# A change to a kernel

A Trainium2 kernel in raw Bass. Each change is traced through the code before it is run; then its result is given, and at the end why.

## The inputs

From the reference program:

~~~python
D_MODEL = 1024
BATCH = 1
SEQ = 1024
DEPTH = 1
D_MIX = 2 * D_MODEL
D_POOL = D_MIX // 2
D_MLSTM = D_MIX - D_POOL
POOL_WINDOWS = (2, 4, 8, 16)
N_POOL_GROUPS = len(POOL_WINDOWS)
POOL_GROUP_DIM = D_POOL // N_POOL_GROUPS
N_HEADS = 4
HEAD_DIM = D_MLSTM // N_HEADS
QKV_BLOCK = 4
N_QKV_BLOCKS = D_MLSTM // QKV_BLOCK
CONV_WIDTH = 5
CHUNK = 128
N_DIRS = 2
EPS = 1e-6
NEG_INF = -1e30
D_MIX_2 = D_MODEL
HEAD_DIM_2 = 64
W_A = D_MIX_2 // 4
W_B = D_MIX_2 // 4
W_C = D_MIX_2 - W_A - W_B
N_HEADS_A = W_A // HEAD_DIM_2
N_Q_HEADS = W_C // HEAD_DIM_2
GQA_GROUP = 4
N_KV_HEADS = N_Q_HEADS // GQA_GROUP
KV_W = N_KV_HEADS * HEAD_DIM_2
CONV_WIDTH_2 = 31
CONV_PAD = CONV_WIDTH_2 // 2
WINDOW = 128
BLOCK = 128
N_BUCKETS = 32
MAX_DISTANCE = 128
LN_EPS = 1e-5
NEG_INF_2 = -1e30
DEEPNORM_ALPHA = (2 * DEPTH) ** 0.25
DEEPNORM_BETA = (8 * DEPTH) ** -0.25
SPLITS = (W_A, W_A, W_A,
          W_B, W_B, W_B,
          W_C, KV_W, KV_W, W_C)
_drawn_inputs = setup_inputs
def setup_inputs(seed=0):
    out = dict(first_inputs(seed))
    for name, value in second_inputs(seed + 1).items():
        if name != "x":
            out[name + "_2"] = value
    return out
def setup_inputs(seed=0):
    import zlib
    import numpy as np
    out = dict(_drawn_inputs(seed))
    spreads = {}
    factors = {'conv_b': 3.953,
     'ln_in_b_2': 2.77,
     'gmlp_ln_g_2': 8.0,
     'gmlp_ln_b_2': 53.043,
     'b_spatial_2': 6.273,
     'conv_b_2': 8.0,
     'conv_ln_g_2': 8.0,
     'conv_ln_b_2': 39.963,
     'attn_sink_2': 64.0,
     'rel_bias_2': 5.475,
     'post_ln_b_2': 2.737}
    for name, (base, spread) in spreads.items():
        noise = np.random.default_rng([zlib.crc32(name.encode()), seed]).standard_normal(out[name].shape)
        drawn = base * np.exp(spread * noise) if base else spread * noise
        out[name] = __import__('jax').numpy.asarray(drawn.astype(out[name].dtype))
    for name, factor in factors.items():
        out[name] = (out[name] * factor).astype(out[name].dtype)
    return out
~~~

## The kernel

This version passes the check below. Parts that the changes do not touch are left out, as marked.

~~~python
from contextlib import ExitStack
import numpy as np
import concourse.bass as bass
from concourse import mybir
F32 = mybir.dt.float32
F32R = mybir.dt.float32r
ALU = mybir.AluOpType
ACT = mybir.ActivationFunctionType
AX_X = mybir.AxisListType.X
P = 128
S = 1024
D = 1024
NT = S // P
KT = D // P
HALF = 512
# ... lines 16 to 21 left out
XPAD = S + 2 * PAD
# ... lines 23 to 30 left out
GPAD = S + 2 * PAD2
HD2 = 64
ALPHA = 2.0 ** 0.25
RELS = 512
BAND = 3 * P
# ... lines 36 to 47 left out
def shape_constants():
# ... lines 49 to 54 left out
    for g, w in enumerate(WINDOWS):
        left = (w - 1) // 2
        right = w - 1 - left
        t = np.concatenate([np.arange(8), np.arange(S - 8, S)])
        count = np.minimum(t + right, S - 1) - np.maximum(t - left, 0) + 1
# ... lines 60 to 82 left out
def build(nc, I, out):
# ... lines 84 to 123 left out
    smz_d = nc.dram_tensor("smz", [P, KT, S], F32).ap()
# ... lines 125 to 130 left out
    with ctx:
        def sb(name, shape, dt=F32):
            return ctx.enter_context(nc.sbuf_tensor(name, shape, dt))
        def region(kb4, *groups):
            found = []
            for group in groups:
                with ExitStack() as tmp:
                    found += [tmp.enter_context(nc.sbuf_tensor(n, s, t)) for n, s, t in group]
            sb(f"pad_{groups[0][0][0]}", [P, kb4])
            return found
        def sem(name):
            return ctx.enter_context(nc.semaphore(name))
        wraw = sb("wraw", [P, KT, CW])
# ... lines 144 to 150 stand in the diff
             ("kt0", [P, NT, HD], F32), ("kt1", [P, NT, HD], F32),
             ("v0", [P, NT, AUG], F32), ("v1", [P, NT, AUG], F32),
             ("ST0", [P, NT, P], F32), ("ST1", [P, NT, P], F32), ("Wb", [P, 2, P], F32),
             ("yt1", [P, HALF], F32), ("tmpj", [P, 2, AUG], F32),
             ("smzb", [P, HALF], F32)],
# ... lines 156 to 168 stand in the diff
        cn = Q[:, 3, :].rearrange("p (t c) -> p t c", t=NT)
        gated = [Q[:, q, :].rearrange("p (m s) -> p m s", m=2) for q in range(3)]
        cacc = gated[2]
        def y2(j, part):
            if j < 4:
                return y2a[:, (j + 2) % 4, part, :]
            return (y2b, y2c)[j // 2 - 2][:, j % 2, part, :]
        (_k, vrow, vrow2, junk, relst, hot,
         px, pta, ptb, sz, yr, pw, pwhi, pwlo,
         hst,
         cva, mzs, _m, wgx, gx, gr, ga, wkx, kx, ak,
         hc0, Pm, kwb, bdh, Amat, hc1, Cst, tmpi, yt0, gs, nM, cols,
         rif, rl, rb, r4, rz, rp, rpc, rms8, rn,
         _y, gob, lgb, lbb, sqj,
         kA, kB, vt, qT2, rbias, sp, pT,
         _a, wsr, wsT, sg, bb, bsb,
         pog, pob) = region(
# ... lines 186 to 188 left out
            [("px", [P, 2, XPAD], F32), ("pta", [P, XPAD], F32), ("ptb", [P, XPAD], F32),
             ("sz", [P, 2, S], F32), ("yr", [P, 2, HALF], F32), ("pw", [P, 2, CW], F32),
             ("pwhi", [P, 2, CW], F32R), ("pwlo", [P, 2, CW], F32R)],
            [("hst", [P, NT, HALF], F32)],
            [("cva", [P, 2, S], F32), ("mzs", [P, 2, HALF], F32), ("_m", [P, KT, P], F32),
# ... lines 194 to 205 left out
            [("kA", [P, S], F32), ("kB", [P, S], F32), ("vt", [P, NT, P], F32), ("qT2", [P, 2, S], F32),
             ("rbias", [P, 4, BAND], F32), ("sp", [P, 2, 2, SPW], F32), ("pT", [P, 2, BAND], F32)],
            [("_a", [P, 5 * S], F32), ("wsr", [P, 4, P], F32), ("wsT", [P, 4, P], F32), ("sg", [P, 2, HALF], F32),
# ... lines 209 to 211 left out
        hcs, tmps = (hc0, hc1), (tmpi, tmpj)
        gsum = cva[:, 0, :]
        yts = (yt0, yt1)
# ... lines 215 to 240 left out
        bank = [ctx.enter_context(nc.psum_tensor(f"bank{i}", [P, 512], F32)) for i in range(4)]
        wide = [ctx.enter_context(nc.psum_tensor(f"wide{m}", [P, S], F32)) for m in range(2)]
        bank += [wide[i // 2][:, i % 2 * 512:(i % 2 + 1) * 512] for i in range(4)]
        names = (
# ... lines 245 to 249 left out
            "t_intra t_h t_x2 t_sp t_cv t_vt t_sc t_pt t_pv "
            "v_chain v_vec v_xn v_ulo v_px v_yr v_ylo v_hp v_ga v_glu v_conv v_gs v_r v_rif v_cols v_hw v_C "
            "v_tot v_h v_hn v_y1 v_h2 v_lnv v_nmr v_xh v_x2lo v_bnv v_ln2 v_ug v_sp v_yab v_cv2 v_s v_rc "
            "v_o v_cg v_pT v_y2lo v_r2 v_gain v_out "
            "a_rel a_ss a_sd a_uhi a_px a_mixhi a_sz a_yhi a_um a_c a_mz a_gsum a_r a_hq a_st a_W a_tmp a_t1 "
            "a_ymhi a_ss2 a_x2hi a_q a_av a_wsT a_glu a_k a_f a_cs "
            "a_p a_pT a_cg a_y2hi a_vt a_out "
# ... lines 257 to 269 left out
        GATE_MUL = {16 * h + m + 2: 4 * (h - 1) + i for h in range(1, NH) for m, i in TURN.items()}
        GATE_LOW = {16 * h + m + 3: 4 * (h - 1) + i for h in range(1, NH) for m, i in TURN.items()}
        def feature_tile(w, i):
            return (i % 2, i // 2) if w in (W_POOL, W_BA, W_BB, W_Q1) else (i // 2, i % 2)
        def head_quarter(n):
            return (2 * (n // 4) + n % 2, n % 4 // 2) if n >= 12 else (n // 2, n % 2)
        def yt_last(i):
            return hc0[:, 2 * i:2 * i + 2, :].rearrange("p a b -> p (a b)")
        def smz_last(i):
            return v0[:, :, :].rearrange("p a b -> p (a b)")[:, i * HALF:(i + 1) * HALF]
        def pair(x):
            g, n, p = x // 16, x % 16 // 2, x % 2
            lo = max(0, n - 1)
            return g, n, p, lo, min(NT, n + 2) - lo
# ... lines 284 to 290 stand in the diff
            if n < 8:
                j, hf = n // 2, n % 2
                return gated[1 if j < 2 else 2][:, j % 2, hf * HALF:(hf + 1) * HALF], j, hf
            g, hf, p, _ = piece(n - 8)
            return gated[g][:, p, hf * HALF:(hf + 1) * HALF], 4 + 2 * g + p, hf
        @block.sync
        def _(sp_):
            def wt(w):
                name, c, layout = plan[w]
                if w >= 1:
                    sp_.wait_ge(s["w_lo"], w)
                if layout == "o":
                    k = c // 2 * HALF
                    sp_.dma_start(wraw[:, :, :].rearrange("p (k b) n -> p k (b n)", b=2), sources[name][k:k + HALF, :].rearrange("(k p) n -> p k n", p=P)
# ... lines 305 to 412 left out
            def gate_rows(n):
                dst = smzb[:, :] if n < 12 else smz_last(n - 12)
# ... lines 415 to 417 left out
            def load_h2(t):
                sp_.dma_start(h2[:, t:t + 2, :], hpool_d[:, t:t + 2, :]).then_inc(s[f"l_h{t // 2}"], 16)
# ... lines 420 to 445 left out
            for t in range(NT):
# ... lines 447 to 449 left out
                sp_.dma_start(res_d[:, t, :], h2[:, t, :]).then_inc(s["o_sp0" if t < 3 else "o_sp1"], 16)
# ... lines 451 to 464 left out
            def biases(g, p):
                for i in (2 * p, 2 * p + 1):
                    band = bass.AP(rel_t, (4 * g + i) * P * RELS + P - 1, [[RELS - 1, P], [1, BAND]])
# ... lines 468 to 475 left out
            for p in range(2):
                sp_.wait_ge(s["v_s"], 30 + 2 * p)
# ... lines 478 to 500 left out
        def _(g_):
# ... lines 502 to 514 left out
            g_.memset(px[:, :, PAD + S:XPAD], 0.0).then_inc(s["g_init"], 1)
# ... lines 516 to 559 left out
            def gate_mul(n):
# ... lines 561 to 563 left out
                g_.tensor_tensor(y, y, smzb[:, :], ALU.mult).then_inc(s["g_ymul"], 1)
            def gate_low(n):
# ... lines 566 to 569 left out
                g_.tensor_tensor(ym_lo[:, j, sl], y, ym_hi[:, j, sl].bitcast(F32), ALU.subtract
                                 ).then_inc(s["g_ymlo"], 1)
            def units(h):
                g_.wait_ge(s["a_hq"], 12 * h + 8)
                g_.wait_ge(s["v_cols"], 1)
                for n in range(16 * h, 16 * h + 16):
# ... lines 576 to 581 left out
                    g_.tensor_tensor(Pm[:, n % 2, :], STs[h % 2][:, ck, :], Wb[:, n % 2, :], ALU.mult
# ... lines 583 to 605 left out
            def gain(t, half):
# ... lines 607 to 609 left out
                g_.tensor_tensor(h2[:, t, sl], h2[:, t, sl], gob[:, sl], ALU.mult).then_inc(s["g_gob"], 1)
# ... lines 611 to 619 left out
            g_.memset(glu[:, :, 0:PAD2], 0.0).then_inc(s["g_init"], 1)
            g_.memset(glu[:, :, PAD2 + S:GPAD], 0.0).then_inc(s["g_init"], 1)
# ... lines 622 to 638 left out
            def sinks(x):
                g, _, p, _, _ = pair(x)
                g_.tensor_copy(sp[:, x % 2, :, BAND], nsink[:, 4 * g + 2 * p:4 * g + 2 * p + 2]
                               ).then_inc(s["g_sk"], 1)
            def scale_p(x):
                g, _, _, _, nb = pair(x)
                g_.wait_ge(s["v_rc"], x + 1)
                for i in range(2):
                    row = sp[:, x % 2, i, BAND - nb * P:BAND]
# ... lines 648 to 671 left out
        def _(pe):
            last = {}
            def take(b, name, value):
                if b in last:
                    pe.wait_ge(s[last[b][0]], last[b][1])
                last[b] = (name, value)
                bank_of[name, value] = b
                return bank[b]
            ring, ring_n = [0, 0], [4]
            def ring_g(name, value):
                b = ring[0] % ring_n[0]
                ring[0] += 1
                return take(b, name, value)
            def ring_x(name, value):
                b = 4 + ring[1] % 4
                ring[1] += 1
                return take(b, name, value)
# ... lines 689 to 693 left out
            def group(w, i, hi, lo, name, value, ks=range(KT), ps=None, whole=True, part=0, parts=1):
# ... lines 695 to 705 left out
                for k in ks:
                    if k >= nk:
                        break
                    if layout == "f":
                        mt, nh = feature_tile(w, i)
                        c, t = slice(mt * P, (mt + 1) * P), slice(nh * HALF, (nh + 1) * HALF)
                        mm = three(ps[:, :], ((wh[:, k, c], wl[:, k, c]), (hi[:, k, t], lo[:, k, t])), k, KT)
                    elif layout == "o":
                        j, t = plan[w][1] // 2 * 4 + k, slice(i * P, (i + 1) * P)
                        mm = three(ps[:, :], ((hi(j)[:, t], lo(j)[:, t]), (wh[:, k, :], wl[:, k, :])),
                                   part * nk + k, parts * nk)
                    else:
                        c, t = slice(0, CW), slice(i * P, (i + 1) * P)
                        mm = three(ps[:, 0:CW],
                                   ((hi[:, k, t], lo[:, k, t]), (wh[:, k, c], wl[:, k, c])), k, KT)
# ... lines 721 to 725 left out
            ps = take(7, "v_vec", 1)
            pe.transpose(ps[:, 0:8], vrow[0:8, :], cst[0:8, C_ID:C_ID + 8]).then_inc(s["t_vec"], 1)
            for t in range(4):
                pe.wait_ge(s["v_xn"], t + 1)
                for j in range(KT - 1):
                    ps = bank[j] if t else take(j, "v_ulo", j + 1)
# ... lines 732 to 734 left out
            ps = take(7, "v_ulo", 8)
# ... lines 736 to 744 left out
            for k in range(KT):
# ... lines 746 to 750 left out
                group(0, 0, u_hi, u_lo, "a_px", 1, ks=range(k, k + 1), ps=ps, whole=False)
            group(0, 1, u_hi, u_lo, "a_px", 2)
# ... lines 753 to 756 left out
            for k in range(KT):
                pe.wait_ge(s["v_ulo"], KT + k + 1)
                group(0, 2, u_hi, u_lo, "a_px", 3, ks=range(k, k + 1), ps=ps)
                if k + 3 < KT:
                    turn_x(k + 3)
            for g in range(4):
                for i in range(0 if g else 3, 4):
                    group(2 * g, i, u_hi, u_lo, "a_px", 4 * g + i + 1)
# ... lines 765 to 773 left out
                for i in range(4):
                    group(2 * g + 1, i, u_hi, u_lo, "a_sz", 4 * g + i + 1)
# ... lines 776 to 784 left out
            pool_lo = lambda j: yp_lo[:, j, :]
# ... lines 786 to 793 left out
            for i in range(4):
                group(W_MX, i, u_hi, u_lo, "a_um", i + 1)
            for n in range(3):
                for i in range(4):
                    group(W_MX + n + 1, i, u_hi, u_lo, "a_um", 4 * n + 4 + i + 1)
            for i in range(4):
                group(W_MZ, i, u_hi, u_lo, "a_mz", i + 1)
# ... lines 801 to 803 left out
            for nh in range(2):
                ps = ring_x("a_gsum", nh + 1)
                for j in range(16):
                    q = 32 * (j % 4)
                    src = cc if j < KT else um
# ... lines 809 to 811 left out
            for i in range(4):
                group(W_MZ + 1, i, u_hi, u_lo, "a_mz", 4 + i + 1)
# ... lines 814 to 820 left out
            for i in range(4):
                group(W_MZ + 2, i, u_hi, u_lo, "a_mz", 8 + i + 1)
# ... lines 823 to 829 left out
            for i in range(4):
                group(W_MZ + 3, i, u_hi, u_lo, "a_mz", 12 + i + 1)
            turns, free = [0], [1, 5, 2, 6, 3, 7]
            def fill(name, value):
                turns[0] += 1
                return take(free[turns[0] % len(free)], name, value)
            def headwise(h, i):
                n, i = i // 4, i % 4
                if n == 0:
# ... lines 839 to 842 left out
                    mm = pe.matmul(ps[:, :], Amat[:, 2 * h + m, :], cc[:, 2 * h + m, nh * HALF:(nh + 1) * HALF],
                                   start=True, stop=True)
                else:
# ... lines 846 to 848 left out
                    for b in range(4):
                        t, m = 2 * i + b // 2, b % 2
                        tt = slice(t * P, (t + 1) * P)
                        if n == 1:
                            mm = pe.transpose(ps[:, b * P:(b + 1) * P], cc[:, 2 * h + m, tt], idn)
# ... lines 854 to 857 left out
            def scores(h, b):
                pe.wait_ge(s["a_hq"], 12 * h + 4)
                ps = fill("a_st", 2 * h + b + 1)
                for i in range(4):
                    t = slice((4 * b + i) * P, (4 * b + i + 1) * P)
                    for k in range(2):
                        mm = pe.matmul(ps[:, i * P:(i + 1) * P], cc[:, 2 * h + k, t], qTs[h % 2][:, k, t],
# ... lines 865 to 878 left out
            def units(h):
# ... lines 880 to 882 left out
                for n in range(16 * h, 16 * h + 16):
                    _, p, d, ck, r = unit(n)
                    if p:
                        i = upd_of(h, p - 1, d)
                        pe.wait_ge(s["v_C"], 2 * i + 2)
                        ps = take(0, "a_tmp", i + 1)
# ... lines 889 to 892 left out
                    if h + 1 < NH:
                        for i in FILL.get(n % 16, ()):
# ... lines 895 to 898 left out
                    ps = take(4 + n % 4, "v_h", n + 1)
                    pe.matmul(ps[:, 0:AUG], Pm[:, n % 2, :], v[:, ck, :], start=True, stop=True
                              ).then_inc(s["t_intra"], 1)
                    if p < NT - 1:
                        m = upd_of(h, p, d)
                        pe.wait_ge(s["g_kw"], m + 1)
                        for k in range(2):
                            ps = take(2 + k, "v_C", 2 * m + k + 1)
# ... lines 907 to 917 left out
            ps = take(6, "v_cols", 1)
# ... lines 919 to 926 left out
            m_lo = lambda j: ym_lo[:, j, :]
            pe.wait_ge(s["g_ymlo"], 8)
            for i, (c, t) in enumerate(out_order()[:8]):
                group(W_OM, t, m_hi, m_lo, "v_h2", i + 1)
                for q in {2: (0, 1), 3: (2, 3)}.get(i, ()):
# ... lines 932 to 935 left out
            def turn_x2(n):
# ... lines 937 to 939 left out
                for i in range(4):
                    mm = pe.transpose(ps[:, i * P:(i + 1) * P], h2[:, 4 * hf + i, j * P:(j + 1) * P], idn)
                mm.then_inc(s["t_x2"], 1)
            begun = {}
            for i, (c, t) in enumerate(PAIR):
# ... lines 945 to 948 left out
                for n in {12: (0, 1, 2, 3), 14: (4, 5), 15: (6, 7)}.get(i, ()):
                    turn_x2(n)
            ps = ring_g("a_glu", 1)
            for k in range(KT):
                pe.wait_ge(s["v_x2lo"], k + 1)
                group(W_BA, 0, x2_hi, x2_lo, "a_glu", 1, ks=range(k, k + 1), ps=ps)
            for w, i in X2_GROUPS[1:4]:
                n = x2_count(W_2 + w, i)
                group(W_2 + w, i, x2_hi, x2_lo, "a_glu", n)
# ... lines 958 to 960 left out
            for k in range(KT):
                pe.wait_ge(s["v_x2lo"], KT + k + 1)
                group(W_BA, 2, x2_hi, x2_lo, "a_glu", 5, ks=range(k, k + 1), ps=ps)
                if k + 11 < 16:
                    turn_x2(k + 11)
            for w, i in X2_GROUPS[5:]:
                n = x2_count(W_2 + w, i)
                group(W_2 + w, i, x2_hi, x2_lo, "a_glu", n)
# ... lines 969 to 971 left out
            for i in range(NT):
                group(W_AV, i, x2_hi, x2_lo, "a_av", i + 1)
            pe.wait_ge(s["l_rows2"], 80)
            ps = take(3, "a_wsT", 1)
# ... lines 976 to 978 left out
            for i in range(4):
                group(W_KV, i, x2_hi, x2_lo, "a_k" if i < 2 else "a_vt", i % 2 + 1)
            for i in range(4):
                group(W_Q0, i, x2_hi, x2_lo, "a_q", i + 1)
                if i < 2:
                    pe.wait_ge(s["a_vt"], 2)
                    ps = take(3, "a_vt", 3 + i)
# ... lines 986 to 989 left out
                if i == 2:
                    pe.wait_ge(s["a_wsT"], 1)
                    ps = take(3, "v_sp", 2)
# ... lines 993 to 996 left out
            for i in range(4):
                group(W_AU, i, x2_hi, x2_lo, "a_f", i + 1)
            for i in range(4):
                group(W_AG, i, x2_hi, x2_lo, "a_f", 4 + i + 1)
            pe.wait_ge(s["v_ln2"], NT)
            for n in range(4):
                m, hf = n // 2, n % 2
                ps = take(4 + n, "v_sp", n + 3)
# ... lines 1005 to 1011 left out
            for i in range(4):
                group(W_CG0, i, x2_hi, x2_lo, "a_f", 8 + i + 1)
                if i == 1:
                    pe.wait_ge(s["v_cv2"], 2 * TAPS2)
                    for b in range(4):
                        ps = take(4 + b, "v_ln2", NT + 2 * b + 2)
                        for k in range(4):
                            t, m = 2 * b + k // 2, k % 2
                            mm = pe.transpose(ps[:, k * P:(k + 1) * P], cacc[:, m, t * P:(t + 1) * P], idn)
                        mm.then_inc(s["t_cv"], 1)
            def pair_scores(x):
                g, n, p, lo, nb = pair(x)
                if x in (0, 1, 16, 17, 24, 25):
                    pe.wait_ge(s["a_q"], {0: 4, 1: 4, 16: 5, 17: 6, 24: 7, 25: 8}[x])
# ... lines 1026 to 1032 stand in the diff
                _, _, _, _, nb = pair(x)
                for i in range(2):
                    pe.wait_ge(s["g_nm"], 2 * x + i + 1)
                    ps = take(4 + i, ("a_pT", "v_pT")[i], x + 1)
                    for b in range(nb):
                        mm = pe.transpose(ps[:, b * P:(b + 1) * P],
                                          sp[:, x % 2, i, BAND - (nb - b) * P:BAND - (nb - b - 1) * P], idn)
# ... lines 1040 to 1052 stand in the diff
                if n < 4:
                    w, i, name, value, hi, lo = W_CG1, n, "v_cg", n + 1, x2_hi, x2_lo
                elif n < 8:
                    w, i, name, value, hi, lo = W_Q1, n - 4, "a_q", n + 1, x2_hi, x2_lo
                else:
                    w, i, name, value, hi, lo = W_O2 + (n - 8) // NT, n % NT, "v_r2", n - 7, y2_hi, y2_lo
                if ks[0] == 0:
                    side_bank[n] = take(b, name, value)
                group(w, i, hi, lo, name, value, ks=ks, ps=side_bank[n])
            side_bank = {}
            y2_hi = lambda j: y2(j, 0)
            y2_lo = lambda j: y2(j, 1)
            pe.wait_ge(s["l_kB"], 32)
            pe.wait_ge(s["a_vt"], 4)
            for i in range(2):
                group(W_BG, i, x2_hi, x2_lo, "a_f", 13 + i, ps=take(2 + i, "a_f", 13 + i))
            pe.wait_ge(s["v_ln2"], 2 * NT)
            for n in range(4):
                m, hf = n // 2, n % 2
                ps = take(4 + n, "a_cs", n + 1)
                for k in range(4):
                    mm = pe.transpose(ps[:, k * P:(k + 1) * P], cn[:, 4 * hf + k, m * P:(m + 1) * P], idn)
                mm.then_inc(s["t_cv"], 1)
            for i in range(2, 4):
                group(W_BG, i, x2_hi, x2_lo, "a_f", 13 + i, ps=take(i, "a_f", 13 + i))
            pair_scores(0)
# ... lines 1079 to 1097 stand in the diff
                    pe.wait_ge(s["v_y2lo"], 14)
                if t >= 4:
                    pe.wait_ge(s["v_y2lo"], 16)
# ... lines 1101 to 1108 stand in the diff
        @block.vector
        def _(ve):
            count = [0]
            def mark(ins):
                count[0] += 1
                ins.then_inc(s["v_chain"], 1)
            def chain(ins):
                count[0] += 1
                ins.then_inc(s["v_chain"], 1)
                ve.wait_ge(s["v_chain"], count[0])
            def scale_x(t):
                ve.wait_ge(s["a_sd"], t + 2)
                chain(ve.reciprocal(rs[:, t:t + 1], sd[:, t:t + 1]))
                ve.tensor_scalar(xr[:, t, :], xr[:, t, :], rs[:, t:t + 1], None, ALU.mult
                                 ).then_inc(s["v_xn"], 1)
            def low_u(n):
# ... lines 1125 to 1128 left out
                ve.scalar_tensor_tensor(u_lo[:, j, sl], ps[:, :], VT[:, V_G + j:V_G + j + 1],
                                        u_hi[:, j, sl].bitcast(F32), ALU.mult, ALU.subtract
# ... lines 1131 to 1148 left out
            for g in range(4):
                w = WINDOWS[g]
                left = (w - 1) // 2
                for m in range(2):
# ... lines 1153 to 1160 left out
                    tot = src[:, PAD - left:PAD - left + S]
                    e = C_EDGE + 16 * g
                    chain(ve.tensor_tensor(tot[:, 0:8], tot[:, 0:8], cst[:, e:e + 8], ALU.mult))
                    chain(ve.tensor_tensor(tot[:, S - 8:S], tot[:, S - 8:S], cst[:, e + 8:e + 16], ALU.mult))
                    ve.scalar_tensor_tensor(px[:, m, PAD:PAD + S], tot, 1.0 / w, px[:, m, PAD:PAD + S],
# ... lines 1166 to 1170 left out
                for m in range(2):
                    ve.wait_ge(s["a_mixhi"], 3 * g + m + 2)
                    ve.tensor_tensor(pxlo[:, m, :], px[:, m, PAD:PAD + S], pxhi[:, m, :].bitcast(F32), ALU.subtract
                                     ).then_inc(s["v_px"], 1)
                ve.wait_ge(s["a_sz"], 4 * g + 4)
                for i in range(5):
# ... lines 1177 to 1184 left out
                    if i:
# ... lines 1186 to 1189 left out
                        ve.tensor_tensor(yp_lo[:, 2 * g + dt, sl], yr[:, n % 2, :],
# ... lines 1191 to 1236 left out
            for j in range(KT):
# ... lines 1238 to 1244 left out
                for q in (0, 1, 3, 4):
                    sh = q - mid
                    a0, a1 = max(0, -sh), S - max(0, sh)
# ... lines 1248 to 1321 left out
            def mix_y(h, i):
# ... lines 1323 to 1336 left out
                ve.scalar_tensor_tensor(y, cc[:, jt, nh * HALF:(nh + 1) * HALF], VT[:, V_SK + jt:V_SK + jt + 1], y,
# ... lines 1338 to 1428 left out
            def sum_h(c, t):
# ... lines 1430 to 1434 left out
                r = h2[:, t, c // 2 * HALF:(c // 2 + 1) * HALF]
# ... lines 1436 to 1445 left out
            def half_stats(t, half):
                return ve.bn_stats(bn[:, t, half, :], h2[:, t, half * HALF:(half + 1) * HALF])
            def tile_stats(t):
# ... lines 1449 to 1453 left out
                else:
                    chain(ve.tensor_tensor(h2[:, t, HALF:D], h2[:, t, HALF:D], gob[:, HALF:D], ALU.mult))
# ... lines 1456 to 1458 left out
            def tile_centre(t):
                chain(ve.scalar_tensor_tensor(h2[:, t, :], h2[:, t, :], mv[:, t, 0:1], lgb[:, :],
                                              ALU.subtract, ALU.mult))
            def tile_scale(t):
                ve.wait_ge(s["a_sd"], 1 + NT + NH + t + 1)
                chain(ve.reciprocal(rs[:, t:t + 1], sd[:, t:t + 1]))
                ve.scalar_tensor_tensor(h2[:, t, :], h2[:, t, :], rs[:, t:t + 1], lbb[:, :],
                                        ALU.mult, ALU.add).then_inc(s["v_xh"], 1)
            def low_x2(n):
# ... lines 1468 to 1471 left out
                ve.tensor_tensor(x2_lo[:, j, sl], ps[:, :], x2_hi[:, j, sl].bitcast(F32), ALU.subtract
# ... lines 1473 to 1512 left out
            for n in range(4):
                m, nh = feature_tile(W_BB, n)
                ve.wait_ge(s["a_glu"], x2_count(W_BB, n))
                gsl = glu[:, m, PAD2 + nh * HALF:PAD2 + (nh + 1) * HALF]
# ... lines 1517 to 1519 left out
            def conv2(q0, q1):
                for q in range(q0, q1):
                    for m in range(2):
                        src, acc = glu[:, m, q:q + S], wide[m][:, :]
# ... lines 1524 to 1538 left out
            def low_y2(n):
                src, j, hf = y_tile(n)
                sl = slice(hf * HALF, (hf + 1) * HALF)
                ve.wait_ge(s["a_y2hi"], n + 1)
                ve.tensor_tensor(y2(j, 1)[:, sl], src, y2(j, 0)[:, sl].bitcast(F32), ALU.subtract
                                 ).then_inc(s["v_y2lo"], 1)
# ... lines 1545 to 1559 left out
            for n in range(4):
                m, sl = n // 2, slice(n % 2 * HALF, (n % 2 + 1) * HALF)
                ve.wait_ge(s["a_f"], 4 + n + 1)
                ve.tensor_tensor(gated[1][:, m, sl], gated[1][:, m, sl], agb[:, m, sl], ALU.mult
# ... lines 1564 to 1581 left out
            for n in range(4):
                low_y2(n)
# ... lines 1584 to 1593 left out
            def pair_scores(x):
                g, n, p, _, nb = pair(x)
                off = P if n == 0 else 0
                if n == 0:
                    ve.wait_ge(s[f"l_rb{p}"], 32 * (g + 1))
                for i in range(2):
                    ps = filled(ve, "t_sc", 2 * x + i + 1, "v_s", 2 * x + i + 1)
                    if x >= 2:
                        ve.wait_ge(s["t_pt"], 2 * x + i - 3)
                    h = 4 * g + 2 * p + i
                    ve.tensor_tensor_reduce(sp[:, x % 2, i, BAND - nb * P:BAND], ps[:, 0:nb * P],
                                            rbias[:, 2 * p + i, off:off + nb * P], 1.0, nsink[:, h:h + 1],
                                            ALU.add, ALU.min, nm[:, x % 2, i:i + 1]).then_inc(s["v_s"], 1)
            def row_scale(x):
                ve.wait_ge(s["a_p"], 2 * x + 2)
                ve.reciprocal(rcx[:, x % 2, :], smx[:, x % 2, :]).then_inc(s["v_rc"], 1)
            def gate_out(x):
                g, n, p, _, _ = pair(x)
                if x == 0:
# ... lines 1613 to 1627 stand in the diff
                    ps = filled(ve, "t_gemm", first[W_CG1] + n + 1, "v_cg", n + 1)
                    y = gated[1][:, m, nh * HALF:(nh + 1) * HALF]
                    ve.wait_ge(s["a_cg"], n + 1)
                    ve.scalar_tensor_tensor(y, y, 1.0, ps[:, :], ALU.add, ALU.mult).then_inc(s["v_cg"], 1)
                elif n >= 8:
                    c, t = (n - 8) // NT, n % NT
                    ps = filled(ve, "t_gemm", first[W_O2] + n - 7, "v_r2", n - 7)
                    ve.wait_ge(l_x[t], 32)
                    r = res[:, t, c * HALF:(c + 1) * HALF]
                    ve.scalar_tensor_tensor(r, r, ALPHA, ps[:, :], ALU.mult, ALU.add).then_inc(s["v_r2"], 1)
            ve.wait_ge(s["g_sk"], 1)
            pair_scores(0)
            for n in range(4, 8):
                src, j, hf = y_tile(n)
                ve.wait_ge(s["a_cs"], n - 3)
                ve.wait_ge(s["a_f"], 12 + n - 3)
                ve.tensor_tensor(src, src, gated[1][:, j - 2, hf * HALF:(hf + 1) * HALF], ALU.mult
                                 ).then_inc(s["v_yab"], 1)
            pair_scores(1)
            row_scale(0)
# ... lines 1648 to 1666 stand in the diff
                ve.wait_ge(s["v_bnv"], stats[0])
                chain(ve.bn_aggr(mv[:, t, :], bn[:, t, :, :].rearrange("p b s -> p (b s)")))
                ve.tensor_scalar(v1_[:, t:t + 1], mv[:, t, 1:2], LN_EPS, None, ALU.add).then_inc(s["v_lnv"], 1)
                mark(ve.scalar_tensor_tensor(res[:, t, :], res[:, t, :], mv[:, t, 0:1], pog[:, :],
                                             ALU.subtract, ALU.mult))
                ve.wait_ge(s["v_chain"], count[0])
                ve.wait_ge(s["a_sd"], 1 + 2 * NT + NH + 2 + t + 1)
                ins = ve.reciprocal(rs[:, t:t + 1], sd[:, t:t + 1])
                if t < LATE_2:
                    ins.then_inc(s["v_gain"], 1)
                    return
                chain(ins)
                ve.scalar_tensor_tensor(res[:, t, :], res[:, t, :], rs[:, t:t + 1], pob[:, :],
# ... lines 1680 to 1692 left out
        def _(ac):
# ... lines 1694 to 1708 left out
            def high_u(n):
                hf, j = n // 8, n % 8
                ps = filled(ac, "t_x", n + 1, "v_ulo", n + 1)
                ac.activation(u_hi[:, j, hf * HALF:(hf + 1) * HALF], ps[:, :], ACT.Copy,
                              scale=VT[:, V_G + j:V_G + j + 1]).then_inc(s["a_uhi"], 1)
            def pooled(g, i):
                m, nh = feature_tile(2 * g, i)
                ps = filled(ac, "t_gemm", first[2 * g] + i + 1, "a_px", 4 * g + i + 1)
                ac.activation(px[:, m, PAD + nh * HALF:PAD + (nh + 1) * HALF], ps[:, :], ACT.Copy
# ... lines 1718 to 1723 left out
            ac.activation(whi[0][:, :, :], wraw[:, :, :], ACT.Copy).then_inc(s["w_hi"], 1)
# ... lines 1725 to 1734 left out
            for g in range(4):
# ... lines 1736 to 1739 left out
                if g == 0:
                    ps = filled(ac, "t_vec", 3, "a_rel", 1)
                    ac.activation(relst[:, :], ps[0:8, :], ACT.Copy).then_inc(s["a_rel"], 1)
# ... lines 1743 to 1746 left out
                ac.activation(pwhi[:, :, :], pw[:, :, :], ACT.Copy).then_inc(s["a_mixhi"], 1)
                for i in range(4):
# ... lines 1749 to 1751 left out
                    if i < 2:
                        ac.wait_ge(s["v_px"], 5 * g + i + 1)
                        ac.activation(pxhi[:, i, :], px[:, i, PAD:PAD + S], ACT.Copy).then_inc(s["a_mixhi"], 1)
                if g == 3:
                    ac.wait_ge(s["t_mix"], 16)
                for i in range(4):
                    n = 4 * g + i
                    ac.wait_ge(s["v_yr"], n + 1)
                    ac.activation(yp_hi[:, 2 * g + i // 2, (i % 2) * HALF:(i % 2 + 1) * HALF], yr[:, n % 2, :],
                                  ACT.Copy).then_inc(s["a_yhi"], 1)
            def conv_silu(j):
                ac.wait_ge(s["v_conv"], j + 1)
                ac.activation(cc[:, j, :], cva[:, j % 2, :], ACT.Silu).then_inc(s["a_c"], 1)
            for h in range(NH):
                for i in range(4):
                    m, nh = i // 2, i % 2
                    ps = filled(ac, "t_gemm", first[W_MX + h] + i + 1, "a_um", 4 * h + i + 1)
                    ac.activation(um[:, 2 * h + m, nh * HALF:(nh + 1) * HALF], ps[:, :], ACT.Copy
# ... lines 1770 to 1775 left out
            for n in range(16):
# ... lines 1777 to 1783 left out
                if n == 3:
                    for nh in range(2):
                        ps = filled(ac, "t_gsum", nh + 1, "a_gsum", nh + 1)
                        ac.activation(gsum[:, nh * HALF:(nh + 1) * HALF], ps[:, :], ACT.Copy).then_inc(s["a_gsum"], 1)
# ... lines 1788 to 1792 left out
            def evac_features(h, i):
# ... lines 1794 to 1801 left out
                if i < 4:
                    m, nh = i // 2, i % 2
                    ac.activation(qTs[h % 2][:, m, nh * HALF:(nh + 1) * HALF], ps[:, :], ACT.Copy
                                  ).then_inc(s["a_hq"], 1)
                elif i < 8:
                    ac.activation(kts[h % 2][:, t:t + 2, :], pv, ACT.Copy).then_inc(s["a_hq"], 1)
                else:
                    ac.activation(vs[h % 2][:, t:t + 2, 0:HD], pv, ACT.Copy).then_inc(s["a_hq"], 1)
            def evac_scores(h, b):
# ... lines 1811 to 1813 left out
                ac.activation(STs[h % 2][:, 4 * b:4 * b + 4, :], ps[:, :].rearrange("p (c t) -> p c t", c=4), ACT.Copy
# ... lines 1815 to 1824 left out
            def weight(n):
# ... lines 1826 to 1830 left out
                ac.activation(Wb[:, n % 2, :], brd(q)[:, d, :], ACT.Exp, bias=cols[:, 3, r:r + 1]
                              ).then_inc(s["a_W"], 1)
            def turned_h(n):
# ... lines 1834 to 1837 left out
                ac.activation(yts[n % 2][:, :], ps[:, :], ACT.Copy, scale=VT[:, j:j + 1]).then_inc(s["a_t1"], 1)
            def skip_part(n):
# ... lines 1840 to 1842 left out
                ac.activation(yt_last(n - 12), cc[:, j, nh * HALF:(nh + 1) * HALF], ACT.Copy,
                              scale=VT[:, V_SK + j:V_SK + j + 1]).then_inc(s["a_t1"], 1)
            def high_y(n):
# ... lines 1846 to 1852 left out
                ac.activation(ym_hi[:, j, nh * HALF:(nh + 1) * HALF], y, ACT.Copy).then_inc(s["a_ymhi"], 1)
# ... lines 1854 to 1858 left out
            def units(h):
                weight(16 * h)
                for n in range(16 * h, 16 * h + 16):
# ... lines 1862 to 1867 left out
                    if p:
# ... lines 1869 to 1872 left out
                        ac.activation(tmps[p % 2][:, d, :], ps[:, 0:AUG], ACT.Copy, scale=cols[:, 0, r:r + 1]
                                      ).then_inc(s["a_tmp"], 1)
                    if h + 1 < NH:
                        for i in FILL.get(m, ()):
# ... lines 1877 to 1910 left out
            def square_h(t, half=1):
# ... lines 1912 to 1916 left out
                ac.activation(sqj[:, 0:HALF], h2[:, t, half * HALF:(half + 1) * HALF], ACT.Square,
# ... lines 1918 to 1921 left out
            def high_x2(*ns):
                for n in ns:
                    hf, j = n // 8, n % 8
                    ps = filled(ac, "t_x2", n + 1, "v_x2lo", n + 1)
                    ac.activation(x2_hi[:, j, hf * HALF:(hf + 1) * HALF], ps[:, :], ACT.Copy
                                  ).then_inc(s["a_x2hi"], 1)
            def glu_part(w, i):
# ... lines 1929 to 1931 left out
                if w == W_BA:
                    ac.activation(glu[:, m, PAD2 + nh * HALF:PAD2 + (nh + 1) * HALF], ps[:, :], ACT.Copy
# ... lines 1934 to 1940 left out
            def high_w(w):
                ac.wait_ge(s["l_wraw"], 16 * (w + 1))
                ac.wait_ge(s["t_gemm"], done(w - 2))
                ac.activation(whi[w % 2][:, :, :], wraw[:, :, :], ACT.Copy).then_inc(s["w_hi"], 1)
# ... lines 1945 to 1971 left out
            for n in range(4):
                ps = filled(ac, "t_gemm", first[W_KV] + n + 1, "a_k" if n < 2 else "a_vt", n % 2 + 1)
                sl = slice((n % 2) * HALF, (n % 2 + 1) * HALF)
                if n < 2:
                    ac.activation(kA[:, sl], ps[:, :], ACT.Copy).then_inc(s["a_k"], 1)
                else:
                    ac.activation(qT2[:, 0, sl], ps[:, :], ACT.Copy).then_inc(s["a_vt"], 1)
# ... lines 1979 to 1983 left out
            ac.activation(wsT[:, :, :], ps[:, :].rearrange("p (h i) -> p h i", h=4), ACT.Copy).then_inc(s["a_wsT"], 1)
            for b in range(2):
                ps = filled(ac, "t_vt", b + 2, "a_vt", 3 + b)
                ac.activation(vt[:, 4 * b:4 * b + 4, :], ps[:, :].rearrange("p (t c) -> p t c", t=4), ACT.Copy
                              ).then_inc(s["a_vt"], 1)
            def queries(w, i, value):
                m, nh = feature_tile(w, i)
                ps = filled(ac, "t_gemm", first[w] + i + 1, "a_q", value)
                ac.activation(qT2[:, m, nh * HALF:(nh + 1) * HALF], ps[:, :], ACT.Copy, scale=-HD2 ** -0.5
# ... lines 1993 to 1997 left out
            def high_y2(n):
                src, j, hf = y_tile(n)
                if n < 8:
                    ac.wait_ge(s["v_yab"], n + 1)
                else:
                    ac.wait_ge(s["v_o"], piece(n - 8)[3] + 1)
                ac.activation(y2(j, 0)[:, hf * HALF:(hf + 1) * HALF], src, ACT.Copy).then_inc(s["a_y2hi"], 1)
# ... lines 2005 to 2009 left out
            for i in range(4):
                features(W_AG, i, agb, 4, ACT.Silu)
# ... lines 2012 to 2014 left out
            for n in range(4):
                high_y2(n)
# ... lines 2017 to 2026 left out
                ac.activation(gated[2][:, m, hf * HALF:(hf + 1) * HALF], ps[:, :], ACT.Silu,
                              scale=VT[:, V_LG + m:V_LG + m + 1], bias=VT[:, V_LB + m:V_LB + m + 1]
                              ).then_inc(s["a_cs"], 1)
            for i in range(2, 4):
                features(W_BG, i, gated[1], 12, ACT.Silu)
            def weights(x):
                nb = pair(x)[4]
                ac.wait_ge(s["g_sk"], x + 2)
                for i in range(2):
                    ac.wait_ge(s["v_s"], 2 * x + i + 1)
                    row = sp[:, x % 2, i, BAND - nb * P:BAND + 1]
                    ac.activation(row, row, ACT.Exp, scale=-1.0, bias=nm[:, x % 2, i:i + 1],
                                  accum_out=smx[:, x % 2, i:i + 1]).then_inc(s["a_p"], 1)
# ... lines 2040 to 2048 stand in the diff
                    ps = filled(ac, "t_gemm", first[W_CG1] + n + 1, "v_cg", n + 1)
                    ac.activation(gated[1][:, m, nh * HALF:(nh + 1) * HALF], ps[:, :], ACT.Tanh, scale=0.5
                                  ).then_inc(s["a_cg"], 1)
                elif n < 8:
                    ac.wait_ge(s["t_sc"], 16 if n < 6 else 32)
                    queries(W_Q1, n - 4, n + 1)
            weights(0)
            for n in range(4, 8):
                high_y2(n)
            side_out(0)
            weights(1)
# ... lines 2060 to 2071 stand in the diff
                if t < LATE_2:
                    ac.wait_ge(s["v_gain"], t + 1)
                    ac.activation(res[:, t, :], res[:, t, :], ACT.Copy, scale=rs[:, t:t + 1]).then_inc(s["a_out"], 1)
_INS = ['x', 'norm_in_g', 'w_in', 'pool_w', 'pool_scale', 'conv_w', 'conv_b', 'w_q', 'w_k', 'w_v', 'w_gates',
        'b_gates', 'mh_norm_w', 'skip_w', 'w_out', 'norm_out_g', 'ln_in_g_2', 'ln_in_b_2', 'w_in_2',
        'gmlp_ln_g_2', 'gmlp_ln_b_2', 'w_spatial_2', 'b_spatial_2', 'conv_w_2', 'conv_b_2', 'conv_ln_g_2',
        'conv_ln_b_2', 'attn_sink_2', 'rel_bias_2', 'w_out_2', 'post_ln_g_2', 'post_ln_b_2']
def kernel(**inputs):
    import numpy as _np
    import concourse.bacc as _bacc
    from concourse import mybir as _mybir
    from concourse.bass_utils import run_bass_kernel_spmd as _run
    nc = _bacc.Bacc("TRN2", target_bir_lowering=False, num_devices=1)
# ... lines 2085 to 2090 left out
    out = nc.dram_tensor("out_0", (1, S, D), F32, kind="ExternalOutput").ap()
# ... lines 2092 to 2094 left out
~~~

## The check

Each version is built for the chip and then run in the instruction-level simulator with its race detector on. The run must end, and the outputs must be finite and agree with the reference within bounds. A version can fail by a data race, a semaphore race, a deadlock, NaN or inf, wrong values, a read of memory that it has not written, or a refusal by the build. The simulator fills memory that was never written with NaN and refuses most reads of bytes that still belong to an earlier tile.

## Change 1, to the kernel above

~~~diff
--- before.py
+++ after.py
@@ -144,7 +144,7 @@
         whi = [sb(f"whi{i}", [P, KT, CW], F32R) for i in range(2)]
         wlo = [sb(f"wlo{i}", [P, KT, CW], F32R) for i in range(2)]
         SL = KT * S
-        (u_hi, u_lo, qT0, qT1, kt0, kt1, v0, v1, ST0, ST1, Wb, yt1, tmpj, smzb, h2, Q, y2a, _q, y2b, glu, _h, agb) = region(
+        (u_hi, u_lo, qT0, qT1, kt0, kt1, v0, v1, ST0, ST1, Wb, yt1, tmpj, smzb, h2, Q, y2a, _q, y2b, glu, _h, agb, _b, pTb) = region(
             2 * SL,
             [("u_hi", [P, KT, S], F32R), ("u_lo", [P, KT, S], F32R)],
             [("qT0", [P, 2, S], F32), ("qT1", [P, 2, S], F32),
@@ -156,13 +156,15 @@
             [("h2", [P, NT, D], F32), ("Q", [P, 4, NT * CW], F32)],
             [("y2a", [P, 4, 2, S], F32R), ("_q", [P, 2, NT * CW], F32), ("y2b", [P, 2, 2, S], F32R)],
             [("glu", [P, 2, GPAD], F32), ("_h", [P, 6 * S - 2 * GPAD - 4], F32), ("agb", [P, 2, S], F32)],
+            [("_b", [P, 2 * SL - 2 * S], F32), ("pTb", [P, 2, S], F32)],
         )
         xr, yp_hi, um, ym_hi, x2_hi, res = region(
             SL, [("xr", [P, NT, D], F32)], [("yp_hi", [P, KT, S], F32R)], [("um", [P, KT, S], F32)],
             [("ym_hi", [P, KT, S], F32R)], [("x2_hi", [P, KT, S], F32R)], [("res", [P, NT, D], F32)])
-        yp_lo, cc, ym_lo, x2_lo, y2c = region(
+        yp_lo, cc, ym_lo, x2_lo, y2c, _c, pTc = region(
             SL, [("yp_lo", [P, KT, S], F32R)], [("cc", [P, KT, S], F32)],
-            [("ym_lo", [P, KT, S], F32R)], [("x2_lo", [P, KT, S], F32R)], [("y2c", [P, 2, 2, S], F32R)])
+            [("ym_lo", [P, KT, S], F32R)], [("x2_lo", [P, KT, S], F32R)], [("y2c", [P, 2, 2, S], F32R)],
+            [("_c", [P, 2 * S], F32), ("pTc", [P, 2, S], F32)])
         qTs, kts, vs, STs = (qT0, qT1), (kt0, kt1), (v0, v1), (ST0, ST1)
         pxhi, pxlo = yp_hi[:, 6:8, :], yp_lo[:, 6:8, :]
         xn = Q[:, 0, :].rearrange("p (t c) -> p t c", t=NT)
@@ -284,7 +286,11 @@
         def piece(i):
             g, hf, p = i // 4, i % 4 // 2, i % 2
             return g, hf, p, 16 * g + 8 * hf + 6 + p
-        PIECE = {piece(i)[3] + 1: i for i in range(8)}
+        PIECES = {piece(i)[3] + 2: (i, i + 1) for i in range(0, 8, 2)}
+        def pT_of(x, i):
+            if x % 2 == 0:
+                return pT[:, i, :]
+            return (pTb if x < 16 else pTc)[:, i, HALF:HALF + BAND]
         SIDE_OUT = {0: 1, 3: 2, 6: 3, 8: 4, 11: 5, 14: 6, 16: 7}
         SIDE_OUT.update({17 + t: 8 + t for t in range(2 * NT)})
         def y_tile(n):
@@ -1026,7 +1032,7 @@
                 for i in range(2):
                     ko = 64 * i
                     keys = kA if i == g else kB
-                    ps = take(i, "v_s", 2 * x + i + 1)
+                    ps = take(6 * (x % 2) + i, "v_s", 2 * x + i + 1)
                     pe.matmul(ps[:, 0:nb * P], qT2[ko:ko + 64, p, n * P:(n + 1) * P],
                               keys[ko:ko + 64, lo * P:(lo + nb) * P], start=True, stop=True).then_inc(s["t_sc"], 1)
             def turn_p(x):
@@ -1040,13 +1046,15 @@
                     mm.then_inc(s["t_pt"], 1)
             def weigh(x):
                 g, _, _, lo, nb = pair(x)
-                ps = take(6 + x % 2, "v_o", x + 1)
+                if x >= 2:
+                    pe.wait_ge(s["v_o"], x - 1)
+                ps = bank[4 + x % 2]
                 pe.wait_ge(s["a_pT"], x + 1)
                 pe.wait_ge(s["v_pT"], x + 1)
                 for b in range(nb):
                     for i in range(2):
-                        mm = pe.matmul(ps[64 * i:64 * i + 64, 0:P], vt[:, lo + b, g * HD2:(g + 1) * HD2],
-                                       pT[:, i, b * P:(b + 1) * P], start=(b == 0), stop=(b == nb - 1))
+                        mm = pe.matmul(ps[64 * i:64 * i + 64, BAND:BAND + P], vt[:, lo + b, g * HD2:(g + 1) * HD2],
+                                       pT_of(x, i)[:, b * P:(b + 1) * P], start=(b == 0), stop=(b == nb - 1))
                 mm.then_inc(s["t_pv"], 1)
             def side(n, ks=range(KT)):
                 b = 2 + n % 2
@@ -1079,19 +1087,24 @@
             side(0)
             pair_scores(1)
             side(1)
-            for x in range(32):
-                if x:
-                    weigh(x - 1)
-                if x == 16:
+            for x0 in range(0, 32, 2):
+                if x0:
+                    weigh(x0 - 2)
+                    weigh(x0 - 1)
+                if x0 + 2 < 32:
+                    pair_scores(x0 + 2)
+                    pair_scores(x0 + 3)
+                if x0 == 16:
                     pe.wait_ge(s["v_y2lo"], 8)
-                turn_p(x)
-                if x + 2 < 32:
-                    pair_scores(x + 2)
-                if x < 16:
-                    for k in range(3 * x, 3 * x + 3):
-                        side(2 + k // KT, range(k % KT, k % KT + 1))
-                else:
-                    side(8 + x - 16)
+                for x in (x0, x0 + 1):
+                    turn_p(x)
+                    if x < 16:
+                        for k in range(3 * x, 3 * x + 3):
+                            side(2 + k // KT, range(k % KT, k % KT + 1))
+                    else:
+                        side(8 + x - 16)
+            weigh(30)
+            weigh(31)
             def tail(i):
                 c, t = TAIL[i]
                 if i == 0:
@@ -1101,8 +1114,6 @@
                 group(W_O2 + 2 + c, t, y2_hi, y2_lo, "v_r2", 17 + i, ps=take(i % 4, "v_r2", 17 + i))
             for i in range(len(TAIL)):
                 tail(i)
-                if i == 0:
-                    weigh(31)
         def filled(eng, t_name, t_value, name, value):
             eng.wait_ge(s[t_name], t_value)
             return bank[bank_of[name, value]]
@@ -1613,15 +1624,15 @@
                     ve.wait_ge(s["a_f"], 12)
                 if x == 16:
                     ve.wait_ge(s["v_cg"], 4)
-                ps = filled(ve, "t_pv", x + 1, "v_o", x + 1)
+                ve.wait_ge(s["t_pv"], x + 1)
                 y = gated[g][:, p, n * P:(n + 1) * P]
-                ve.tensor_tensor(y, ps[:, 0:P], y, ALU.mult).then_inc(s["v_o"], 1)
+                ve.tensor_tensor(y, bank[4 + x % 2][:, BAND:BAND + P], y, ALU.mult).then_inc(s["v_o"], 1)
             def turned(x):
                 nb = pair(x)[4]
                 ps = filled(ve, "t_pt", 2 * x + 2, "v_pT", x + 1)
-                if x:
-                    ve.wait_ge(s["t_pv"], x)
-                ve.tensor_copy(pT[:, 1, 0:nb * P], ps[:, 0:nb * P]).then_inc(s["v_pT"], 1)
+                if x >= 2:
+                    ve.wait_ge(s["t_pv"], x - 1)
+                ve.tensor_copy(pT_of(x, 1)[:, 0:nb * P], ps[:, 0:nb * P]).then_inc(s["v_pT"], 1)
             def side_out(n):
                 if n < 4:
                     m, nh = feature_tile(W_CG1, n)
@@ -1648,19 +1659,26 @@
             side_out(0)
             for n in range(4, 8):
                 low_y2(n)
-            for x in range(33):
-                if x + 1 < 32:
-                    row_scale(x + 1)
-                if x:
-                    gate_out(x - 1)
-                if x < 32:
-                    turned(x)
-                if x + 2 < 32:
-                    pair_scores(x + 2)
-                if x in SIDE_OUT:
-                    side_out(SIDE_OUT[x])
-                if x in PIECE:
-                    low_y2(8 + PIECE[x])
+            for x0 in range(0, 34, 2):
+                if x0:
+                    gate_out(x0 - 2)
+                    gate_out(x0 - 1)
+                if x0 < 32:
+                    row_scale(x0 + 1)
+                    turned(x0)
+                if x0 + 2 < 32:
+                    pair_scores(x0 + 2)
+                if x0 in SIDE_OUT:
+                    side_out(SIDE_OUT[x0])
+                for i in PIECES.get(x0, ()):
+                    low_y2(8 + i)
+                if x0 < 32:
+                    turned(x0 + 1)
+                if x0 + 2 < 32:
+                    row_scale(x0 + 2)
+                    pair_scores(x0 + 3)
+                if x0 + 1 in SIDE_OUT:
+                    side_out(SIDE_OUT[x0 + 1])
             def final_norm(t):
                 ve.bn_stats(bn[:, t, 1, :], res[:, t, HALF:D]).then_inc(s["v_bnv"], 1)
                 stats[0] += 1
@@ -2040,9 +2058,9 @@
             def turned(x):
                 nb = pair(x)[4]
                 ps = filled(ac, "t_pt", 2 * x + 1, "a_pT", x + 1)
-                if x:
-                    ac.wait_ge(s["t_pv"], x)
-                ac.activation(pT[:, 0, 0:nb * P], ps[:, 0:nb * P], ACT.Copy).then_inc(s["a_pT"], 1)
+                if x >= 2:
+                    ac.wait_ge(s["t_pv"], x - 1)
+                ac.activation(pT_of(x, 0)[:, 0:nb * P], ps[:, 0:nb * P], ACT.Copy).then_inc(s["a_pT"], 1)
             def side_out(n):
                 if n < 4:
                     m, nh = feature_tile(W_CG1, n)
@@ -2060,12 +2078,12 @@
             for x in range(33):
                 if x < 32:
                     turned(x)
+                for i in PIECES.get(x, ()):
+                    high_y2(8 + i)
                 if x in SIDE_OUT:
                     side_out(SIDE_OUT[x])
                 if x + 2 < 32:
                     weights(x + 2)
-                if x in PIECE:
-                    high_y2(8 + PIECE[x])
             for t in range(NT):
                 ac.wait_ge(s["v_lnv"], NH + NT + 2 + t + 1)
                 root(sd[:, t:t + 1], v1_[:, t:t + 1])
~~~

### Trace

1. Hunks in order.
- Region 1 gains `_b` and `pTb`. The third region gains `_c` and `pTc`.
- `PIECE` becomes `PIECES`, and `pT_of` picks a buffer by pair parity.
- PE `pair_scores` takes banks `6*(x%2)+i`.
- `weigh` drops `take`, waits `v_o`, and writes columns 384:512 of `bank[4 + x % 2]`.
- The PE loop goes by twos, and `weigh(31)` leaves the tail.
- DVE `gate_out` reads the new columns, and `turned` waits `t_pv >= x-1`. The DVE loop goes by twos.
- ACT `turned` gets the same relaxed wait, and `high_y2` moves ahead of `side_out`.

2. New bytes: does `pTb` overlay live data? `_b` is 14S floats, so `pTb` is [14S,16S) of 16S. `Q` starts at 8S, so `Q[:, 3]` (`cn`) is exactly that range. `y2b` starts at 12S, so its j=5 slice, both parts, is also that range. PE transposes `cn` before `pair_scores(0)`. The first write of `pTb` is `turned(1)`, behind `t_pt`, which is later on PE, where matmuls complete in order. `y2(5)` columns 512 and up are written by piece 3, which waits `v_o >= 16`. That means `weigh(15)`, the last reader of `pTb`, has finished. Piece 1 writes only columns 0:512, while `pTb` uses 512:896. No overlap in time.

3. `pTc` is [2S,4S), the j=7 slice of `y2c` and part of `x2_lo`. Its first write is `turned(17)`. The last `x2_lo` reader in the loop is `side(7)`, with k=47 at x=15, ahead of `turn_p(17)` on PE. Piece 7, the writer of j=7 upper half, waits `v_o >= 32`. Piece 5 writes columns 0:512. Closed by `ac.wait_ge(s["v_o"], piece(n - 8)[3] + 1)`.

4. `pT` reuse: `turned(x)` and `turned(x-2)` share a buffer. The wait `t_pv >= x-1` means `weigh(x-2)` is complete. At x=17 the buffer switches to `pTc`; at x=16 the even buffer was read by `weigh(14)`, covered by `t_pv >= 15`. The operands are F32 in SBUF, legal for both writers and for PE.

5. Score banks: x=0 uses 0,1; x=1 uses 6,7; x=2 uses 0,1 and waits `v_s >= 1` and 2 through `take`. The earlier users of 6,7 (`a_cs` 3 and 4) are in `last`. The score columns of `sp[x%2]` are rewritten only after `t_pt >= 2x+i-3`, which is `turn_p(x-2)`. For x=3, i=0 that is 3, the first transpose of x=1. Good.

6. Is there a deadlock? At x0=0, DVE needs `a_p >= 4` for `row_scale(1)`, met by `weights(1)` before ACT's loop. `turned(0)` needs `turn_p(0)`; PE first issues scores 2 and 3, whose banks are free after `v_s` 4. `row_scale(2)` needs `weights(2)`, in ACT trip 0 after `turned(0)`. The Pool loop's order is left out; its counts are unchanged.

7. Trip x0=16: PE runs `weigh(14)`, `weigh(15)`, scores 18 and 19, then waits `v_y2lo >= 8`, met before the DVE loop. ACT at x=16 runs `turned(16)`, then `high_y2(10)` and `(11)`, which wait `v_o` 15 and 16 from DVE's `gate_out(14)` and `(15)` in the same trip. DVE then reaches `low_y2`. `side(9)` takes bank 3 behind `a_q` 8, from ACT `side_out(7)` at x=16. No cycle. Scores 16 and 17 at x0=14 need `a_q` 5 and 6, from sides 4 and 5, complete by x=10.

8. The end: `weigh(30)` and `weigh(31)` precede the tail, DVE trip 32 runs `gate_out(30)`, `(31)`, `side_out(23)` and pieces 6 and 7. `v_y2lo` reaches 8+8=16, as the tail requires.

9. Banks 4 and 5 now hold two kinds of data: `turn_p` output in columns 0:384 and `weigh` output in 384:512. Bytes are disjoint, since nb is at most 3. The accumulation is also sound: halves at partitions 0:64 and 64:128 lie in different quadrants, and no transpose runs between the matmuls of one `weigh`.

10. Are different engines kept apart on bank 4? Take x0=2. PE has issued `turn_p(0)` and `turn_p(1)`, then `weigh(0)` writes bank 4. It waits `a_pT >= 1` and `v_pT >= 1`, with no `v_o` wait for x=0. `turn_p(1)` also put its i=0 output in bank 4, and ACT `turned(1)` reads it, raising `a_pT` to 2. Does anything make `weigh(0)` wait for 2? The intervening `side` pieces use banks 2 and 3 and wait for `v_cg` or `a_q` counts; the ACT side output before `turned(1)` does not follow it. Nothing printed orders them. PE may write bank 4 while ACT reads bank 4, over the same quadrants.

11. Second place: `gate_out(0)` on DVE reads bank 4 columns 384:512 after `t_pv >= 1`. PE meanwhile reaches `turn_p(2)`, whose `take(4, "a_pT", 3)` waits only `a_pT >= 2`. Does `g_nm >= 5` help? It follows `v_rc >= 3`, `row_scale(2)`, which DVE issues in trip 0, before `gate_out(0)` in trip 2. The score takes wait `v_s` values also from trip 0. So `turn_p(2)` writes bank 4 with no order against DVE's read. The same holds for `gate_out(1)` and `turn_p(2)` i=1 in bank 5, and for a middle trip such as `gate_out(14)` with `turn_p(16)`.

12. The Trainium skill, "PSUM — Partial Sum Buffer", says that two different engines on one bank and 32-partition quadrant collide even at disjoint columns, with an error and wrong data, and that guards must go by bank and quadrant. The removed `take(6 + x % 2, ...)` kept `weigh` output in a bank whose reader PE waited for. The direct `bank[4 + x % 2]` records nothing in `last`, so the `take` in `turn_p` does not wait for `v_o`.

13. Weighing: byte ranges, buffer reuse, counts and progress hold. The unordered bank sharing of steps 10 and 11 recurs on every trip and is first met around `weigh(0)` and `turn_p(2)`. The forecast is a PSUM bank conflict between PE and ACT or DVE. The doubt is whether actual overlap or bank-level tracking exposes it, because the bytes never meet.

Verdict before the run: it fails with a data race (chance of passing: 41 in 100).

### Result

The version failed with a data race.

~~~text
PsumBankConflict: PSUM bank conflict (core 0): Activation READ(wide0) and the earlier PE WRITE(wide0) both use PSUM bank 4, partitions 0-31, and nothing orders them: the earlier instruction is PE instruction #4264 and engine Activation is only synchronized with PE instructions through #4250.
Prior Instruction I-6574 :  PE Matmult out=[dt.float32@wide0_set+384:[[1024, 64], [1, 128]]] in=[dt.float32@pT_set+128:[[768, 128], [1, 128]], dt.float32@vt_set+128:[[1024, 128], [1, 64]]] start_tensor_calc=False stop_tensor_calc=True tile_size=(128, 64) tile_position=(0, 0) 
Current Instruction I-11939 : ACT Activation wait:S[t_pt]>=3 out=[dt.float32@pTb_set+512:[[2048, 128], [1, 256]]] in=[dt.float32@wide0_set:[[1024, 128], [1, 256]], 0, 1, 0] func=ActivationFunctionType.Copy  update:S[a_pT]++1
~~~

## Trying a fix

Step 10: the PE Matmult at `wide0_set+384` is `weigh(0)`, PE #4264; the Activation waiting `t_pt >= 3` is `turned(1)`, ordered only through #4250. Step 11 names the reverse crossing. A repair needs both directions ordered, so `weigh` must enter bank 4 or 5 through `take`.

~~~diff
--- before.py
+++ after.py
@@ -1047,7 +1047,5 @@
             def weigh(x):
                 g, _, _, lo, nb = pair(x)
-                if x >= 2:
-                    pe.wait_ge(s["v_o"], x - 1)
-                ps = bank[4 + x % 2]
+                ps = take(4 + x % 2, "v_o", x + 1)
                 pe.wait_ge(s["a_pT"], x + 1)
                 pe.wait_ge(s["v_pT"], x + 1)
~~~

`take` makes `weigh(0)` wait `a_pT >= 2` and `weigh(1)` wait `v_pT >= 2`; `turn_p(2)` then waits `v_o` 1 and 2. The dropped `v_o` wait is implied by that chain. The new waits could close a cycle, but `turned(x0 + 1)` precedes DVE's next trip, whose `gate_out` calls come first and need only `weigh`. A later fault in left-out Pool ordering remains the main doubt; a pass is likely. Chance of passing: 85 in 100.

The patched version passed the check.

The run confirms that `take` closes the crossings of steps 10 and 11; the patched version was not run on a chip. This is a cure: real waits are added. It gives up the overlap of `turn_p(x)` with the earlier `gate_out` reads in its banks. The try's "must enter bank 4 or 5 through `take`" is too strict: explicit waits for the same counts in `weigh` and `turn_p` would order the same accesses. The forecast's "need only `weigh`" is false: `gate_out(0)` also waits `a_f` 12 and `gate_out(16)` waits `v_cg` 4. Its Pool doubt concerned left-out lines.

## Why change 1 failed

The rule that decides is the Trainium skill's, on its PSUM page: accesses by two engines must be ordered when they share a bank and a 32-partition quadrant, whatever the columns. Before the change `weigh` had banks 6 and 7 to itself once the pair loop began, and `take(6 + x % 2, "v_o", x + 1)` held each `weigh` from the third on behind the last `gate_out` in its bank.

A chip would be at risk too: the same page reports a collision error and wrong reads when a PE write overlaps a ScalarE read.

The trace in hindsight. Step 10 decided it. Step 9 is right that the bytes in banks 4 and 5 are disjoint, but that does not excuse the sharing.

Step 11's second crossing is real by the code but not in the message; in the patched version `turn_p(2)` waits `v_o` 1 and 2. Step 6 left the Pool loop open because its lines are left out; the patched version's pass shows no fault there under this check. The doubt in step 13, whether disjoint bytes escape the check, is settled: it judges by bank and partitions.

To carry over. When a change moves an output into a PSUM bank that another output already uses, check that any two accesses by different engines to the same bank and 32-partition quadrant are ordered, by a wait or a chain of waits, even at disjoint columns. Indexing `bank[...]` directly skips both the wait that `take` makes and the record on which the next `take` of that bank waits.
